# A change to a kernel

A Trainium2 kernel in raw Bass. Each change is traced through the code before it is run; then its result is given, and at the end why.

## The inputs

From the reference program:

~~~python
D_MODEL = 2048
BATCH = 1
SEQ = 256
DEPTH = 1
N_ATTN_HEADS = 8
HEAD_DIM = 128
D_ATTN = N_ATTN_HEADS * HEAD_DIM
D_CONV = D_MODEL - D_ATTN
D_MIX = D_ATTN + D_CONV
D_IN = 3 * D_ATTN + 2 * D_CONV
DILATED_BRANCHES = ((128, 1), (512, 4), (2048, 16))
BLK = 128
CONV_WIDTH = 31
D_FF = ((-(-8 * D_MODEL // 3) + 255) // 256) * 256
D_PLE = 256
EPS = 1e-6
kernel_name = "hymba_dilated_attn_conformer_conv_hybrid"
_drawn_inputs = setup_inputs
def setup_inputs(seed: int = 0) -> dict:
    key = jax.random.key(seed)
    ks = jax.random.split(key, 20)
    def nrm(k, shape, scale):
        return jax.random.normal(k, shape, jnp.float32) * scale
    def gain(k, n):
        return 1.0 + 0.02 * jax.random.normal(k, (DEPTH, n), jnp.float32)
    return {
        "x": nrm(ks[0], (BATCH, SEQ, D_MODEL), 1.0),
        "p": nrm(ks[1], (DEPTH, BATCH, SEQ, D_PLE), 1.0),
        "g_mix": gain(ks[2], D_MODEL),
        "w_in": nrm(ks[3], (DEPTH, D_MODEL, D_IN), D_MODEL ** -0.5),
        "w_dw": nrm(ks[4], (DEPTH, CONV_WIDTH, 1, D_CONV), CONV_WIDTH ** -0.5),
        "b_dw": nrm(ks[5], (DEPTH, D_CONV), 0.02),
        "g_conv_ln": gain(ks[6], D_CONV),
        "b_conv_ln": nrm(ks[7], (DEPTH, D_CONV), 0.02),
        "w_out": nrm(ks[8], (DEPTH, D_MIX, D_MODEL), D_MIX ** -0.5),
        "g_ffn": gain(ks[9], D_MODEL),
        "w_gate": nrm(ks[10], (DEPTH, D_MODEL, D_FF), D_MODEL ** -0.5),
        "w_up": nrm(ks[11], (DEPTH, D_MODEL, D_FF), D_MODEL ** -0.5),
        "w_down": nrm(ks[12], (DEPTH, D_FF, D_MODEL), D_FF ** -0.5),
        "g_ple": gain(ks[13], D_MODEL),
        "w_pgate": nrm(ks[14], (DEPTH, D_MODEL, D_MODEL), D_MODEL ** -0.5),
        "b_pgate": nrm(ks[15], (DEPTH, D_MODEL), 0.02),
        "w_ple": nrm(ks[16], (DEPTH, D_PLE, D_MODEL), D_PLE ** -0.5),
        "g_final": 1.0 + 0.02 * jax.random.normal(ks[17], (D_MODEL,), jnp.float32),
    }
def setup_inputs(seed=0):
    import zlib
    import numpy as np
    out = dict(_drawn_inputs(seed))
    spreads = {}
    factors = {'g_mix': 5.547,
     'b_dw': 10.19,
     'g_conv_ln': 18.975,
     'b_conv_ln': 19.963,
     'g_ffn': 4.358,
     'g_ple': 64.0,
     'b_pgate': 64.0,
     'g_final': 8.0}
    for name, (base, spread) in spreads.items():
        noise = np.random.default_rng([zlib.crc32(name.encode()), seed]).standard_normal(out[name].shape)
        drawn = base * np.exp(spread * noise) if base else spread * noise
        out[name] = __import__('jax').numpy.asarray(drawn.astype(out[name].dtype))
    for name, factor in factors.items():
        out[name] = (out[name] * factor).astype(out[name].dtype)
    return out
~~~

## The kernel

This version passes the check below. Parts that the changes do not touch are left out, as marked.

~~~python
import concourse.bass as bass
from concourse import mybir
from contextlib import ExitStack
F32 = mybir.dt.float32
F32R = mybir.dt.float32r
I32 = mybir.dt.int32
ALU = mybir.AluOpType
ACT = mybir.ActivationFunctionType
AX = mybir.AxisListType
P = 128
T = 256
TT = T // P
D = 2048
KC = D // P
NP = 512
HEADS, DH = 8, 128
D_ATTN = HEADS * DH
D_CONV = D - D_ATTN
CC = D_CONV // P
TAPS = 31
PAD = TAPS - 1
D_FF = 5632
FP = D_FF // NP
D_PLE = 256
EPS = 1e-6
SCALE = float(DH) ** -0.5
NEG = -1e30
# ... lines 28 to 33 stand in the diff
FFN0 = WO_C + 16
LOOP0 = FFN0 + 16
LOOPS = FP - 1
PER_LOOP = 24
PLE0 = LOOP0 + PER_LOOP * LOOPS
# ... lines 39 to 41 left out
WARM_UPS = (6, 1, 3)
RAW = 4
SLOTS = 4
AHEAD = SLOTS
LAST = END - 8
LAST_PIECES = [(0, slice(0, NP)), (1, slice(0, NP // 2)), (1, slice(NP // 2, NP))]
# ... lines 48 to 58 left out
CONV_STEPS = [(18, 48), (48, 84)]
CONV_OPS = 4 * (TAPS - 1)
MEAN_AT, VAR_AT, SPREAD_AT = 85, 88, 89
G_MIX, G_FFN, G_PLE, B_DW, G_LN, B_LN, N_PAR = 0, 16, 32, 48, 56, 64, 72
def by_pool(m):
    return m < POOL_UNTIL and (m % 4 == 3 or m % 2 == 1 and m >= POOL_HALF)
def lo_count(m, it=0):
    return sum(by_pool(i) == by_pool(m) for i in range(m + 1)) + PER_LOOP * it
def taps_done(g, m):
    first, end = CONV_STEPS[g]
# ... lines 69 to 75 left out
def hybrid_decoder_layer(nc, x, p, g_mix, w_in, w_dw, b_dw, g_conv_ln, b_conv_ln, w_out, g_ffn,
                         w_gate, w_up, w_down, g_ple, w_pgate, b_pgate, w_ple, g_final, out):
    x_rows = x[0].rearrange("(t p) d -> p t d", p=P)
# ... lines 79 to 82 left out
    w_in_v, w_out_v, w_gate_v, w_up_v = by_rows(w_in), by_rows(w_out), by_rows(w_gate), by_rows(w_up)
    w_down_v, w_pgate_v, w_ple_v = by_rows(w_down), by_rows(w_pgate), by_rows(w_ple)
    with ExitStack() as ctx:
        def sb(name, shape, dt=F32):
            return ctx.enter_context(nc.sbuf_tensor(name, shape, dt))
        def sem(name):
            return ctx.enter_context(nc.semaphore(name))
        w_raw = sb("w_raw", [P, RAW, 4, NP])
        w_hi = sb("w_hi", [P, SLOTS, 2, NP], F32R)
        w_lo = sb("w_lo", [P, SLOTS, 2, NP], F32R)
        nT_hi = sb("nT_hi", [P, KC, T], F32R)
        nT_lo = sb("nT_lo", [P, KC, T], F32R)
        oT_hi = sb("oT_hi", [P, KC, T], F32R)
        oT_lo = sb("oT_lo", [P, KC, T], F32R)
        pleT_hi = sb("pleT_hi", [P, 2, T], F32R)
        pleT_lo = sb("pleT_lo", [P, 2, T], F32R)
        h = sb("h", [P, TT, D])
        ident = sb("ident", [P, P])
        mean_w = sb("mean_w", [P, P])
        par = sb("par", [P, N_PAR])
        taps = sb("taps", [P, CC, 32])
        rb = sb("rb", [P, T])
        count = sb("count", [P, 384])
# ... lines 106 to 137 left out
        p_raw = part(6384, TT, D_PLE)
        taps_raw = part(6896, D_CONV)
        par_raw = part(7920, P)
# ... lines 141 to 143 left out
        pw = part(2048, TT, D)
        b_rows = part(6144, D)
        gf_rows = part(8192, D)
        ps = [ctx.enter_context(nc.psum_tensor(f"ps{i}", [P, NP], F32)) for i in range(8)]
        LOW = [(ps[0], ps[1]), (ps[2], ps[3])]
        HIGH = [(ps[4], ps[5]), (ps[6], ps[7])]
        PLE_BANKS = [LOW[0], LOW[1], HIGH[1], LOW[0]]
        SCORES_BANK, LN_BANK = ps[4], ps[5]
        def values_bank(hd):
            return SCORES_BANK if hd in (5, 7) else ps[7]
        def conv_sum(c):
            if c < 6:
                bank = ps[4] if c < 2 else ps[5]
                return bank[:, (c % 2) * T:(c % 2 + 1) * T]
# ... lines 158 to 163 stand in the diff
        def slot_of(m):
            if LAST <= m < LAST + 4:
                return spare_hi[:, m - LAST], spare_lo[:, m - LAST]
            return w_hi[:, m % SLOTS], w_lo[:, m % SLOTS]
        def slot_free(engine, m, it=0):
            if LAST <= m < LAST + 4:
                engine.wait_ge(half_done, PG0)
            elif m >= LAST + 4:
                engine.wait_ge(half_done, m - 2 * SLOTS + 1)
# ... lines 173 to 179 stand in the diff
        hi_ready, lo_ready, lo_ready_pool = sem("hi_ready"), sem("lo_ready"), sem("lo_ready_pool")
        half_done = sem("half_done")
        panel_read = sem("panel_read")
        consts_ready, ident_ready, pad_ready, dist_ready = sem("consts_ready"), sem("ident_ready"), sem("pad_ready"), sem("dist_ready")
        par_turned, par_ready = sem("par_turned"), sem("par_ready")
        small_turned, taps_ready, pleT_hi_ready, pleT_ready = sem("small_turned"), sem("taps_ready"), sem("pleT_hi_ready"), sem("pleT_ready")
        mask_step = sem("mask_step")
        hT_done, nT_hi_ready, nT_ready = sem("hT_done"), sem("nT_hi_ready"), sem("nT_ready")
        sq_ready, sum_ready, msq_ready, rstd_ready = sem("sq_ready"), sem("sum_ready"), sem("msq_ready"), sem("rstd_ready")
        rb_spread, rb_ready, q_scale_ready = sem("rb_spread"), sem("rb_ready"), sem("q_scale_ready")
        gate_c_ready, u_ready = sem("gate_c_ready"), sem("u_ready")
        conv_step, tap0_ready, conv_added = sem("conv_step"), sem("tap0_ready"), sem("conv_added")
        mean_ready, centered, dev_squared, dev_added, var_ready = sem("mean_ready"), sem("centered"), sem("dev_squared"), sem("dev_added"), sem("var_ready")
        ln_spread, ln_scaled, ln_silu, convT_hi_ready, convT_ready = sem("ln_spread"), sem("ln_scaled"), sem("ln_silu"), sem("convT_hi_ready"), sem("convT_ready")
        scores_ready, masked_ready, ntop_ready, exp_ready = sem("scores_ready"), sem("masked_ready"), sem("ntop_ready"), sem("exp_ready")
        den_ready, rden_ready, prob_ready = sem("den_ready"), sem("rden_ready"), sem("prob_ready")
        probT_turned, probT_ready, o_done, oT_hi_ready, oT_ready = sem("probT_turned"), sem("probT_ready"), sem("o_done"), sem("oT_hi_ready"), sem("oT_ready")
        h_ready = sem("h_ready")
        table_loaded = sem("table_loaded")
        swish_ready, act_ready, actT_turned, actT_hi_ready, actT_ready = sem("swish_ready"), sem("act_ready"), sem("actT_turned"), sem("actT_hi_ready"), sem("actT_ready")
        pw_ready, gate_in, gate_p_ready, gated = sem("pw_ready"), sem("gate_in"), sem("gate_p_ready"), sem("gated")
        hg_ready, hg_last_ready, y_left_ready, y_right_ready, last_done = sem("hg_ready"), sem("hg_last_ready"), sem("y_left_ready"), sem("y_right_ready"), sem("last_done")
# ... lines 202 to 208 stand in the diff
                        sp.wait_ge(lo_ready, lo_count(last - 1))
# ... lines 210 to 231 stand in the diff
                        sp.dma_start(taps_raw[0:TAPS, :], w_dw[0, :, 0, :]).then_inc(small_loaded, 16)
                        sp.dma_start(p_raw[:, :, :], p_rows).then_inc(small_loaded, 16)
                    load(n, w_in_v[:, 4 * k:4 * k + 4, column:column + NP])
                    n += 1
            for blocks in ((0,), (1,), (2, 3)):
                for c in range(4):
                    for k in blocks:
                        load(n, w_out_v[:, 4 * k:4 * k + 4, c * NP:(c + 1) * NP])
                        n += 1
            for w in (w_gate_v, w_up_v):
                for k in range(4):
                    load(n, w[:, 4 * k:4 * k + 4, 0:NP])
                    n += 1
            sp.wait_ge(convT_ready, 2)
            sp.wait_ge(oT_ready, HEADS)
            sp.dma_start(b_rows, b_pgate[0].partition_broadcast(P)).then_inc(rows_loaded, 16)
            sp.dma_start(gf_rows, g_final.partition_broadcast(P)).then_inc(rows_loaded, 16)
# ... lines 249 to 255 left out
            for c in range(2):
                load(n, w_ple_v[:, :, 2 * c * NP:2 * (c + 1) * NP],
                     dst=w_raw[:, n % RAW].rearrange("p (k f) n -> p k (f n)", f=2))
# ... lines 259 to 266 left out
            for i, (t, right, cols) in enumerate(OUT_PIECES):
                sp.wait_ge(y_right_ready if right else y_left_ready, i // 2 + 1)
                sp.dma_start(out_rows[:, t, cols], h[:, t, cols]).then_inc(out_stored[i], 16)
            for stored in out_stored:
                sp.wait_ge(stored, 16)
        @block.gpsimd
        def _(pool):
            nc.gpsimd.memset(ident[:, :], 0.0).then_inc(ident_ready, 1)
# ... lines 275 to 277 left out
            nc.gpsimd.affine_select(out=ident[:, :], in_=ident[:, :], compare_op=ALU.not_equal, fill=1.0,
# ... lines 279 to 282 left out
            def root(norm, order, tiles=slice(0, TT)):
# ... lines 284 to 286 left out
                nc.gpsimd.tensor_tensor(rstd[:, norm, tiles], msq[:, norm, tiles], power[:, tiles], ALU.pow).then_inc(rstd_ready, 1)
            def split_lo(m):
                pool.wait_ge(hi_ready, m + 1)
                slot_free(pool, m)
                rows = slice(2 * (m % 2), 2 * (m % 2) + 2)
# ... lines 292 to 298 stand in the diff
                    nc.gpsimd.tensor_tensor(group_sum[:, :, :], conv[:, 0:2], conv[:, 2:4], ALU.add).then_inc(conv_added, 1)
                    pool.wait_ge(conv_added, 1)
                    nc.gpsimd.tensor_tensor(group_sum[:, 0], group_sum[:, 0], group_sum[:, 1], ALU.add).then_inc(conv_added, 1)
                if m == AHEAD + MEAN_AT - 2:
                    pool.wait_ge(conv_step, 2 * CONV_OPS)
# ... lines 304 to 306 left out
                if m == AHEAD + MEAN_AT + 2:
                    root(4, 1)
                if m == AHEAD + MEAN_AT:
# ... lines 310 to 319 left out
            for c in range(3):
                pool.wait_ge(sq_ready, 8 * 3 + 2 * (c + 1))
                for t in range(TT):
                    cols = slice(c * NP, (c + 1) * NP)
                    nc.gpsimd.tensor_tensor(h[:, t, cols], h[:, t, cols], gf_rows[:, cols], ALU.mult).then_inc(hg_ready, 1)
            for t in range(TT):
                root(3, 4 + t, slice(t, t + 1))
# ... lines 327 to 336 stand in the diff
            squares = [0]
            def sum_squares(norm, c):
                for t in range(TT):
                    square(norm, t, c, slice(c * NP, (c + 1) * NP))
            def square(norm, t, at, cols):
                if squares[0]:
                    sc.wait_ge(sq_ready, squares[0])
# ... lines 344 to 356 stand in the diff
                    sc.wait_ge(probT_turned, hd - 1)
                for lo, hi, t in ((0, P, 0), (P, 384, 1)):
                    ins = nc.scalar.activation(prob[:, hd % 2, lo:hi], masked[:, hd % 2, lo:hi], ACT.Exp,
                                               scale=q_scale[:, t:t + 1], bias=ntop[:, hd, t:t + 1])
                ins.then_inc(exp_ready, 1)
            def divide(hd):
                sc.wait_ge(rden_ready, hd + 1)
                for lo, hi, t in ((0, P, 0), (P, 384, 1)):
                    ins = nc.scalar.activation(prob[:, hd % 2, lo:hi], prob[:, hd % 2, lo:hi], ACT.Copy,
                                               scale=rden[:, hd, t:t + 1])
                ins.then_inc(prob_ready, 1)
            sc.dma_start(par_raw[0:KC, :], g_mix[0].rearrange("(r c) -> r c", c=P)).then_inc(par_loaded, 16)
# ... lines 369 to 380 stand in the diff
                if IN_PANELS[q] == "q1":
                    sc.wait_ge(scores_ready, 4)
                for b in range(2):
                    bank = pair_of(q)[b]
                    if kind == "v":
                        ins = nc.scalar.activation(v_sb[:, b, g * NP:(g + 1) * NP], bank[:, :], ACT.Copy, scale=rstd[:, 0, b:b + 1])
                    else:
# ... lines 388 to 401 stand in the diff
                for g in range(2):
                    if m == CONV_STEPS[g][0]:
                        sc.wait_ge(u_ready, g + 1)
                        sc.wait_ge(pad_ready, 1)
# ... lines 406 to 411 stand in the diff
                        ins.then_inc(tap0_ready, 1)
                    if m == 16 * (g + 1):
                        sc.wait_ge(panel_read, 2 * g + 2)
                        nc.scalar.activation(gate_c[:, :, :], gate_c[:, :, :], ACT.Sigmoid).then_inc(gate_c_ready, 1)
                for hd in range(HEADS):
# ... lines 417 to 420 left out
                    if m == TURN_AT[hd] + 1:
# ... lines 422 to 424 left out
                        nc.scalar.activation(probT[:, hd % 4], ps[6][:, 0:384], ACT.Copy).then_inc(probT_ready, 1)
                    if m == VALUES_AT[hd] + 1:
                        sc.wait_ge(o_done, hd + 1)
                        nc.scalar.activation(oT_hi[:, hd], values_bank(hd)[:, 0:T], ACT.Copy).then_inc(oT_hi_ready, 1)
# ... lines 429 to 438 left out
                if m in (SPREAD_AT + 1, SPREAD_AT + 2):
                    first = 4 * (m - SPREAD_AT - 1)
                    for c in range(first, first + 4):
                        if c % 2 == 0:
                            sc.wait_ge(ln_scaled, c // 2 + 1)
                        nc.scalar.activation(conv[:, c], conv[:, c], ACT.Silu, scale=par[:, G_LN + c:G_LN + c + 1],
                                             bias=par[:, B_LN + c:B_LN + c + 1]).then_inc(ln_silu, 1)
                if m == SPREAD_AT + 3:
                    for i in range(2):
                        sc.wait_ge(ln_silu, 4 * i + 4)
                        nc.scalar.activation(oT_hi[:, HEADS + 4 * i:HEADS + 4 * i + 4], conv[:, 4 * i:4 * i + 4],
                                             ACT.Copy).then_inc(convT_hi_ready, 1)
# ... lines 451 to 484 left out
            for m in range(PLE0, END):
                if m == PLE0 + 1:
                    act_hi(LOOPS)
                for c in {PLE0 + 1: (0,), PLE0 + 2: (1,), PLE0 + 4: (2, 3)}.get(m, ()):
                    sc.wait_ge(half_done, PLE0 + (2 if c < 2 else 4))
# ... lines 490 to 506 left out
            for i, (t, cols) in enumerate(LAST_PIECES):
# ... lines 508 to 510 left out
                square(3, t, 3 + cols.start * 2 // NP, slice(3 * NP + cols.start, 3 * NP + cols.stop))
                if cols.stop == NP:
                    sc.wait_ge(rstd_ready, 5 + t)
                    for tile, right, out_cols in OUT_PIECES:
                        if tile == t and right:
                            sc.wait_ge(hg_ready, 6)
                            sc.wait_ge(hg_last_ready, i + 1)
                            nc.scalar.activation(h[:, t, out_cols], h[:, t, out_cols], ACT.Identity,
                                                 scale=rstd[:, 3, t:t + 1]).then_inc(y_right_ready, 1)
        @block.vector
        def _(ve):
            def split_lo(m, it=0):
                ve.wait_ge(hi_ready, m + 1 + PER_LOOP * it)
                slot_free(ve, m, it)
# ... lines 525 to 539 stand in the diff
                ve.wait_ge(sum_ready, norm + 1)
                nc.vector.tensor_scalar(msq[:, norm], msq[:, norm], 1.0 / D, EPS, ALU.mult, ALU.add).then_inc(msq_ready, 1)
            def along_tokens(n):
                return rb[:, :].unsqueeze(1).broadcast_to([P, n, T])
            def add_panel(q, c, done, it=0):
                ve.wait_ge(half_done, done + PER_LOOP * it)
                for t in range(TT):
                    cols = slice(c * NP, (c + 1) * NP)
                    ins = nc.vector.tensor_tensor(h[:, t, cols], pair_of(q)[t][:, :], h[:, t, cols], ALU.add)
                ins.then_inc(panel_read, 1)
            def conv_ops(m):
                for g, (first, end) in enumerate(CONV_STEPS):
                    if first <= m < end:
                        for i in range(taps_done(g, m), taps_done(g, m + 1)):
# ... lines 554 to 558 left out
                            dst = conv[:, c] if tap == TAPS - 1 else conv_sum(c)
# ... lines 560 to 562 left out
            def mask_steps(m):
# ... lines 564 to 573 left out
                if m == 7:
                    ve.wait_ge(mask_step, 5)
                    nc.vector.scalar_tensor_tensor(count[:, :], dist, 0.0, branches, ALU.is_ge, ALU.mult).then_inc(mask_step, 1)
                    ve.wait_ge(mask_step, 6)
                    nc.vector.tensor_scalar(mask[:, :], count[:, :], 0.0, NEG, ALU.is_equal, ALU.mult).then_inc(mask_step, 1)
            def row_max(hd):
# ... lines 580 to 585 left out
                for lo, hi, t in ((0, P, 0), (P, 384, 1)):
                    ins = nc.vector.tensor_tensor_reduce(
                        out=masked[:, hd % 2, lo:hi], in0=SCORES_BANK[:, lo:hi], in1=mask[:, lo:hi],
                        scale=1.0, scalar=3 * NEG, op0=ALU.add, op1=ALU.max, accum_out=top[:, hd, t:t + 1])
                ins.then_inc(masked_ready, 1)
                ve.wait_ge(masked_ready, hd + 1)
                nc.vector.scalar_tensor_tensor(ntop[:, hd], top[:, hd], -1.0, q_scale[:, :], ALU.mult, ALU.mult).then_inc(ntop_ready, 1)
            def normalise(hd):
                ve.wait_ge(exp_ready, hd + 1)
                for lo, hi, t in ((0, P, 0), (P, 384, 1)):
                    ins = nc.vector.tensor_tensor_reduce(
                        out=prob[:, hd % 2, lo:hi], in0=prob[:, hd % 2, lo:hi], in1=count[:, lo:hi],
                        scale=1.0, scalar=0.0, op0=ALU.mult, op1=ALU.add, accum_out=den[:, hd, t:t + 1])
                ins.then_inc(den_ready, 1)
                ve.wait_ge(den_ready, hd + 1)
                nc.vector.reciprocal(rden[:, hd], den[:, hd]).then_inc(rden_ready, 1)
# ... lines 602 to 608 stand in the diff
                    ve.wait_ge(scores_ready, 4)
                if name == "cg1":
                    ve.wait_ge(u_ready, 1)
                for b in range(2):
                    dst = {"k": kT[:, 2 * b:2 * b + 2], "cg": gate_c[:, 2 * b:2 * b + 2],
                           "cv": u[:, 4 * g + 2 * b:4 * g + 2 * b + 2, PAD:PAD + T]}[kind]
                    ins = nc.vector.tensor_tensor(dst, pair_of(q)[b][:, :].rearrange("p (c t) -> p c t", c=2), along_tokens(2), ALU.mult)
                ins.then_inc(panel_read, 1)
# ... lines 617 to 648 stand in the diff
                for g in range(2):
                    if m == 16 * (g + 1) + 1:
                        ve.wait_ge(gate_c_ready, g + 1)
                        ve.wait_ge(panel_read, 2 * g + 2)
                        nc.vector.tensor_tensor(u[:, 4 * g:4 * g + 4, PAD:PAD + T], u[:, 4 * g:4 * g + 4, PAD:PAD + T],
                                                gate_c[:, :, :], ALU.mult).then_inc(u_ready, 1)
                for hd in range(HEADS):
# ... lines 656 to 659 left out
                    if m == VALUES_AT[hd] + (2 if hd < HEADS - 1 else 1):
                        ve.wait_ge(oT_hi_ready, hd + 1)
                        nc.vector.tensor_tensor(oT_lo[:, hd], values_bank(hd)[:, 0:T], oT_hi[:, hd].bitcast(F32), ALU.subtract).then_inc(oT_ready, 1)
# ... lines 663 to 675 left out
            def ln_steps(m):
                def wide(tokens):
                    return tokens.unsqueeze(1).broadcast_to([P, 2, T])
                if m == MEAN_AT:
                    ve.wait_ge(mean_ready, 1)
                    for i in range(4):
                        c = slice(2 * i, 2 * i + 2)
                        nc.vector.tensor_tensor(conv[:, c], conv[:, c], wide(LN_BANK[:, 0:T]), ALU.subtract).then_inc(centered, 1)
                if m == VAR_AT:
                    ve.wait_ge(var_ready, 1)
                    nc.vector.tensor_scalar(msq[:, 4], LN_BANK[:, 0:TT], EPS, None, ALU.add).then_inc(msq_ready, 1)
# ... lines 687 to 767 left out
            def last_gated(i):
# ... lines 769 to 771 left out
                nc.vector.tensor_tensor(gate_p[:, t, cols], gate_p[:, t, cols], pw[:, t, h_cols], ALU.mult).then_inc(gated, 1)
                ve.wait_ge(gated, 6 + i + 1)
                nc.vector.tensor_tensor(h[:, t, h_cols], h[:, t, h_cols], gate_p[:, t, cols], ALU.add).then_inc(h_ready, 1)
            def last_gain(i):
# ... lines 776 to 778 left out
                nc.vector.tensor_tensor(h[:, t, h_cols], h[:, t, h_cols], gf_rows[:, h_cols], ALU.mult).then_inc(hg_last_ready, 1)
            ve.wait_ge(h_ready, 3)
            for i, (t, cols) in enumerate(LAST_PIECES):
# ... lines 782 to 791 left out
                nc.vector.tensor_scalar(msq[:, 3, t:t + 1], msq[:, 3, t:t + 1], 1.0 / D, EPS, ALU.mult, ALU.add).then_inc(msq_ready, 1)
# ... lines 793 to 795 left out
                for tile, right, out_cols in OUT_PIECES:
                    if tile == t and not right:
                        nc.vector.tensor_scalar(h[:, t, out_cols], h[:, t, out_cols], rstd[:, 3, t:t + 1], None, ALU.mult).then_inc(y_left_ready, 1)
        @block.tensor
        def _(pe):
            def arrived(m, it=0):
                pe.wait_ge(lo_ready_pool if by_pool(m) else lo_ready, lo_count(m, it))
            def tokens_by_columns(m, banks, x_hi, x_lo, first, last, it=0):
                arrived(m, it)
                s = m % SLOTS
                for k in range(2):
                    for t in range(TT):
                        rows = slice(t * P, (t + 1) * P)
                        start, stop = first and k == 0, last and k == 1
                        nc.tensor.matmul(banks[t][:, :], x_hi[:, k, rows], w_hi[:, s, k], start=start, stop=False)
# ... lines 811 to 816 stand in the diff
                for k in range(2):
                    for c in range(4):
                        dst = banks[c // 2][:, (c % 2) * T:(c % 2 + 1) * T]
                        cols = slice(c * P, (c + 1) * P)
                        start, stop = first and k == 0 and c % 2 == 0, last and k == 1
                        nc.tensor.matmul(dst, w_hi[:, s, k, cols], x_hi[:, k], start=start, stop=False, skip_group_check=True)
                        nc.tensor.matmul(dst, w_hi[:, s, k, cols], x_lo[:, k], start=False, stop=False, skip_group_check=True)
                        ins = nc.tensor.matmul(dst, w_lo[:, s, k, cols], x_hi[:, k], start=False, stop=stop, skip_group_check=True)
                ins.then_inc(half_done, 1)
            def turn(src, c, banks, chunks=range(4)):
                for k in chunks:
                    for t in range(TT):
                        at = (k % 2) * T + t * P
                        ins = nc.tensor.transpose(banks[k // 2][:, at:at + P], src[:, t, c * NP + k * P:c * NP + (k + 1) * P], ident[:, :])
                return ins
            def turn_h(norm, c, banks):
                turn(h, c, banks).then_inc(hT_done, 1)
# ... lines 834 to 850 left out
            def values(hd):
# ... lines 852 to 859 left out
                cols = slice(hd * DH, (hd + 1) * DH)
# ... lines 861 to 863 left out
            def spread(norm, bank, at):
                for t in range(TT):
                    ins = nc.tensor.matmul(bank[:, at + t * P:at + (t + 1) * P], rstd[:, norm, t:t + 1].broadcast_to([P, P]),
                                           ident[:, :], start=True, stop=True)
                return ins
            def before(m):
                if m == 0:
# ... lines 871 to 908 stand in the diff
                    if m == TURN_AT[hd]:
                        turn_probs(hd)
                    if m == VALUES_AT[hd]:
                        values(hd)
                if m == MEAN_AT:
# ... lines 914 to 918 left out
                if m == VAR_AT:
                    pe.wait_ge(dev_added, 3)
                    for t in range(TT):
# ... lines 922 to 934 left out
                for c in range(4):
                    if m == WO_C + 4 * (c + 1) + 2:
                        pe.wait_ge(panel_read, Q_WO_C + c + 1)
                        pe.wait_ge(nT_ready, 4 + c)
                        turn_h(1, c, HIGH[0])
                    if m == FFN0 + 2 * c:
                        pe.wait_ge(nT_ready, 4 + c + 1)
            def turn_last(c):
                pe.wait_ge(panel_read, Q_DOWN_LAST + c + 1)
                if c:
                    pe.wait_ge(nT_ready, 8 + c)
                else:
                    pe.wait_ge(pw_ready, 4)
                turn_h(2, c, LOW[0])
            def turn_act(j):
                pe.wait_ge(act_ready, j + 1)
                pe.wait_ge(panel_read, Q_DOWN - 1 + 4 * j)
                turn(act, 0, HIGH[0]).then_inc(actT_turned, 1)
            def warm_up(times):
                for _ in range(times):
                    nc.tensor.matmul(ps[7][:, 0:P], mean_w[:, :], mean_w[:, :], start=True, stop=True)
            pe.wait_ge(consts_ready, 1)
            warm_up(WARM_UPS[0])
            pe.wait_ge(ident_ready, 2)
            pe.wait_ge(par_loaded, 16)
# ... lines 960 to 967 stand in the diff
                product(m, pair_of(q), nT_hi[:, rows], nT_lo[:, rows], k == 0, k == 7)
            for q0, start, halves, k0 in ((Q_WO_A, WO_A, 2, 0), (Q_WO_B, WO_B, 2, 4), (Q_WO_C, WO_C, 4, HEADS)):
                for c in range(4):
                    for k in range(halves):
                        m = start + halves * c + k
# ... lines 973 to 975 left out
                        rows = slice(k0 + 2 * k, k0 + 2 * k + 2)
                        tokens_by_columns(m, pair_of(q0 + c), oT_hi[:, rows], oT_lo[:, rows], k == 0, k == halves - 1)
            for m in range(FFN0, LOOP0):
# ... lines 979 to 982 left out
                rows = slice(2 * k, 2 * k + 2)
                tokens_by_columns(m, LOW[(m - FFN0) // 8], nT_hi[:, rows], nT_lo[:, rows], k == 0, k == 7)
            with pe.Fori(0, LOOPS) as it:
                pe.wait_ge(swish_ready, it + 1)
                for k in range(8):
                    if k == 2:
                        turn_act(it)
                    rows = slice(2 * k, 2 * k + 2)
                    tokens_by_columns(LOOP0 + k, LOW[0], nT_hi[:, rows], nT_lo[:, rows], k == 0, k == 7, it)
                pe.wait_ge(act_ready, it + 1)
                for k in range(8):
                    rows = slice(2 * k, 2 * k + 2)
                    tokens_by_columns(LOOP0 + 8 + k, LOW[1], nT_hi[:, rows], nT_lo[:, rows], k == 0, k == 7, it)
                pe.wait_ge(actT_ready, it + 1)
                for c in range(4):
                    pe.wait_ge(panel_read, Q_DOWN + c - 1 + 4 * it)
                    for k in range(2):
                        rows = slice(2 * k, 2 * k + 2)
                        tokens_by_columns(LOOP0 + 16 + 2 * c + k, pair_of(Q_DOWN + c), oT_hi[:, rows], oT_lo[:, rows], k == 0, k == 1, it)
            for c in range(2):
# ... lines 1003 to 1007 left out
                for k in range(2):
                    m = PLE0 + 2 * c + k
                    arrived(m)
                    for f in range(2):
                        if c == 1 and k == 0 and f == 1:
                            pe.wait_ge(pw_ready, 1)
                        for t in range(TT):
                            rows = slice(t * P, (t + 1) * P)
                            dst = PLE_BANKS[2 * c + f][t][:, :]
# ... lines 1017 to 1021 left out
            for c in range(4):
# ... lines 1023 to 1025 left out
                for k in range(2):
                    if k == 0 and c >= 2:
                        turn_last(c - 2)
                    rows = slice(2 * k, 2 * k + 2)
                    tokens_by_columns(DOWN0 + 2 * c + k, pair_of(Q_DOWN_LAST + c), oT_hi[:, rows], oT_lo[:, rows], k == 0, k == 1)
            for c in range(3):
# ... lines 1032 to 1035 left out
                for k in range(8):
# ... lines 1037 to 1040 left out
                    rows = slice(2 * k, 2 * k + 2)
                    tokens_by_columns(PG0 + 8 * c + k, pair_of(Q_PG + c), nT_hi[:, rows], nT_lo[:, rows], k == 0, k == 7)
            pe.wait_ge(gate_in, 4)
            for i, (t, cols) in enumerate(LAST_PIECES):
                for m in range(LAST, END):
# ... lines 1046 to 1048 left out
                    for k in range(2):
                        row = 2 * (m - LAST) + k
                        dst, tok = last_banks[i][:, cols], slice(t * P, (t + 1) * P)
# ... lines 1052 to 1071 left out
~~~

## The check

Each version is built for the chip and then run in the instruction-level simulator with its race detector on. The run must end, and the outputs must be finite and agree with the reference within bounds. A version can fail by a data race, a semaphore race, a deadlock, NaN or inf, wrong values, a read of memory that it has not written, or a refusal by the build. The simulator fills memory that was never written with NaN and refuses most reads of bytes that still belong to an earlier tile.

## Change 1, to the kernel above

~~~diff
--- before.py
+++ after.py
@@ -28,6 +28,10 @@
 IN0 = 0
 IN_PANELS = ["cv0", "cg0", "cv1", "cg1", "q0", "k0", "v0", "q1", "k1", "v1"]
 IN_COLUMN = {"q": 0, "k": D_ATTN, "v": 2 * D_ATTN, "cv": 3 * D_ATTN, "cg": 3 * D_ATTN + D_CONV}
+PAIRED = 16
+VALUE_COLUMN, GATE_COLUMN = IN_COLUMN["cv"], IN_COLUMN["cg"]
+X_TURN_AT = {1: 2, 2: 5, 3: 9}
+SMALL_AT, RB_AT = 10, 15
 WO_A = IN0 + 8 * len(IN_PANELS)
 WO_B = WO_A + 8
 WO_C = WO_B + 8
@@ -158,6 +162,8 @@
             return conv[:, c]
         last_banks = [HIGH[1][0], HIGH[1][1], LOW[1][0]]
         def pair_of(q):
+            if q == 2:
+                return HIGH[1]
             return LOW[q % 2] if q < Q_DOWN else HIGH[q % 2]
         spare_hi = oT_hi[:, :, :].rearrange("p (s k a) t -> p s k (a t)", k=2, a=2)
         spare_lo = oT_lo[:, :, :].rearrange("p (s k a) t -> p s k (a t)", k=2, a=2)
@@ -173,7 +179,11 @@
             elif m >= SLOTS:
                 engine.wait_ge(half_done, m - SLOTS + 1 + PER_LOOP * it)
         raw_ready = [sem(f"raw_ready{i}") for i in range(RAW)]
-        raw_first, x_first, hT_first, nT_hi_first, nT_first = sem("raw_first"), sem("x_first"), sem("hT_first"), sem("nT_hi_first"), sem("nT_first")
+        raw_first = [sem(f"raw_first{i}") for i in range(4)]
+        raw_value = [sem(f"raw_value{i}") for i in range(RAW)]
+        raw_gate = [sem(f"raw_gate{i}") for i in range(RAW)]
+        x_first, hT_first, nT_hi_first, nT_first = sem("x_first"), sem("hT_first"), sem("nT_hi_first"), sem("nT_first")
+        hi_first, lo_first = sem("hi_first"), sem("lo_first")
         x_loaded = [sem(f"x_loaded{i}") for i in range(4)]
         par_loaded, small_loaded, rows_loaded = sem("par_loaded"), sem("small_loaded"), sem("rows_loaded")
         out_stored = [sem(f"out_stored{i}") for i in range(len(OUT_PIECES))]
@@ -202,7 +212,7 @@
         block = ctx.enter_context(nc.Block())
         @block.sync
         def _(sp):
-            def load(n, src, it=0, dst=None):
+            def slot_split(n, it=0):
                 if n >= RAW:
                     last = 2 * (n - RAW) + 1
                     if by_pool(last):
@@ -210,22 +220,33 @@
                         sp.wait_ge(lo_ready_pool, lo_count(last))
                     else:
                         sp.wait_ge(lo_ready, lo_count(last, it))
+            def load(n, src, it=0, dst=None):
+                slot_split(n, it)
                 sp.dma_start(w_raw[:, n % RAW] if dst is None else dst, src).then_inc(raw_ready[n % RAW], 16)
-            n = 0
-            for panel in IN_PANELS:
+            def load_x(at, count, x_sem):
+                sp.dma_start(h[:, :, at:at + count], x_rows[:, :, at:at + count]).then_inc(x_sem, 16)
+            def load_value(n):
+                slot_split(n)
+                sp.dma_start(w_raw[:, n % RAW, 0:2], w_in_v[:, 2 * n:2 * n + 2, VALUE_COLUMN:VALUE_COLUMN + NP]).then_inc(raw_value[n % RAW], 16)
+            def load_gate(n):
+                sp.dma_start(w_raw[:, n % RAW, 2:4], w_in_v[:, 2 * n:2 * n + 2, GATE_COLUMN:GATE_COLUMN + NP]).then_inc(raw_gate[n % RAW], 16)
+            load_x(0, NP // 2, x_first)
+            for i, column in enumerate((VALUE_COLUMN, VALUE_COLUMN, GATE_COLUMN, GATE_COLUMN)):
+                sp.dma_start(w_raw[:, 0, i], w_in_v[:, i % 2, column:column + NP]).then_inc(raw_first[i], 16)
+            load_x(NP // 2, NP // 2, x_loaded[0])
+            load_value(1)
+            load_x(NP, NP, x_loaded[1])
+            load_gate(1)
+            for n in range(2, PAIRED // 2):
+                load_value(n)
+                load_gate(n)
+                if n in (2, 4):
+                    load_x((n // 2 + 1) * NP, NP, x_loaded[n // 2 + 1])
+            n = PAIRED // 2
+            for panel in IN_PANELS[2:]:
                 column = IN_COLUMN[panel[:-1]] + NP * int(panel[-1])
                 for k in range(4):
-                    if n == 0:
-                        for rows, cols, x_sem, w_sem in ((slice(0, 2), slice(0, NP // 2), x_first, raw_first),
-                                                         (slice(2, 4), slice(NP // 2, NP), x_loaded[0], raw_ready[0])):
-                            sp.dma_start(h[:, :, cols], x_rows[:, :, cols]).then_inc(x_sem, 16)
-                            sp.dma_start(w_raw[:, 0, rows], w_in_v[:, rows, column:column + NP]).then_inc(w_sem, 16)
-                        n += 1
-                        continue
-                    if n < 4:
-                        cols = slice(n * NP, (n + 1) * NP)
-                        sp.dma_start(h[:, :, cols], x_rows[:, :, cols]).then_inc(x_loaded[n], 16)
-                    if n == 4:
+                    if n == PAIRED // 2:
                         for at, v, rows in ((G_FFN, g_ffn, KC), (G_PLE, g_ple, KC), (B_DW, b_dw, CC),
                                             (G_LN, g_conv_ln, CC), (B_LN, b_conv_ln, CC)):
                             sp.dma_start(par_raw[at:at + rows, :], v[0].rearrange("(r c) -> r c", c=P)).then_inc(small_loaded, 16)
@@ -292,7 +313,7 @@
                 nc.gpsimd.tensor_tensor(w_lo[:, m % SLOTS], w_raw[:, (m // 2) % RAW, rows],
                                         w_hi[:, m % SLOTS].bitcast(F32), ALU.subtract).then_inc(lo_ready_pool, 1)
             for m in filter(by_pool, range(POOL_UNTIL)):
-                if m == AHEAD + 7:
+                if m == AHEAD + 15:
                     root(0, 0)
                 if m == AHEAD + 51:
                     pool.wait_ge(conv_step, CONV_OPS)
@@ -327,10 +348,10 @@
         @block.scalar
         def _(sc):
             def split_hi(m, it=0):
-                if m == 0:
-                    sc.wait_ge(raw_first, 16)
+                if m < PAIRED:
+                    sc.wait_ge((raw_gate if m % 2 else raw_value)[(m // 2) % RAW], 16 * (m // 2 // RAW + 1) - (16 if m // 2 % RAW == 0 else 0))
                 else:
-                    sc.wait_ge(raw_ready[(m // 2) % RAW], 16 * (m // 2 // RAW + 1) + 48 * it)
+                    sc.wait_ge(raw_ready[(m // 2) % RAW], 16 * (m // 2 // RAW + 1 - PAIRED // 2 // RAW) + 48 * it)
                 slot_free(sc, m, it)
                 rows = slice(2 * (m % 2), 2 * (m % 2) + 2)
                 nc.scalar.activation(slot_of(m)[0], w_raw[:, (m // 2) % RAW, rows], ACT.Copy).then_inc(hi_ready, 1)
@@ -344,13 +365,20 @@
                 nc.scalar.activation(junk[:, 0:cols.stop - cols.start], h[:, t, cols], ACT.Square,
                                      accum_out=sq[:, norm, t, at:at + 1]).then_inc(sq_ready, 1)
                 squares[0] += 1
+            def split_hi_first(m, k):
+                sc.wait_ge(raw_first[2 * m + k], 16)
+                ins = nc.scalar.activation(w_hi[:, m, k], w_raw[:, 0, 2 * m + k], ACT.Copy)
+                ins.then_inc(hi_ready if k else hi_first, 1)
+            def gain_hi_first(k):
+                sc.wait_ge(hT_first, 1)
+                nc.scalar.activation(nT_hi[:, k], HIGH[0][0][:, k * T:(k + 1) * T], ACT.Identity,
+                                     scale=par[:, G_MIX + k:G_MIX + k + 1]).then_inc(nT_hi_first, 1)
             def gain_hi(norm, g_at, c, banks, chunks=range(4)):
-                first = chunks == range(2)
-                sc.wait_ge(hT_first if first else hT_done, 4 * norm + c + 1)
+                sc.wait_ge(hT_done, 4 * norm + c + 1)
                 for k in chunks:
                     ins = nc.scalar.activation(nT_hi[:, 4 * c + k], banks[k // 2][:, (k % 2) * T:(k % 2 + 1) * T],
                                                ACT.Identity, scale=par[:, g_at + 4 * c + k:g_at + 4 * c + k + 1])
-                ins.then_inc(nT_hi_first if first else nT_hi_ready, 1)
+                ins.then_inc(nT_hi_ready, 1)
             def exps(hd):
                 sc.wait_ge(ntop_ready, hd + 1)
                 if hd >= 2:
@@ -369,12 +397,14 @@
             sc.wait_ge(consts_ready, 2)
             nc.scalar.activation(warm[:, :], power[:, :], ACT.Copy).then_inc(table_loaded, 1)
             sc.wait_ge(par_ready, 1)
-            for m in range(AHEAD):
-                if m < 2:
-                    gain_hi(0, G_MIX, 0, HIGH[0], range(2 * m, 2 * m + 2))
+            for k in range(2):
+                gain_hi_first(k)
+                split_hi_first(0, k)
+            for k in range(2):
+                split_hi_first(1, k)
+            gain_hi(0, G_MIX, 0, HIGH[0], range(2, 4))
+            for m in range(2, AHEAD):
                 split_hi(m)
-                if m == 2:
-                    gain_hi(0, G_MIX, 1, HIGH[1])
             def take_panel(q):
                 kind, g = IN_PANELS[q][0], int(IN_PANELS[q][-1])
                 sc.wait_ge(half_done, 8 * (q + 1))
@@ -388,14 +418,16 @@
                         ins = nc.scalar.activation(qT[:, 2 * b:2 * b + 2], bank[:, :].rearrange("p (c t) -> p c t", c=2), ACT.Copy)
                 ins.then_inc(panel_read, 1)
             def step(m):
-                for c in range(2, 4):
-                    if m == 2 * c - 2:
+                for c in range(1, 4):
+                    if m == X_TURN_AT[c]:
                         gain_hi(0, G_MIX, c, HIGH[c % 2])
-                if m in (1, 3, 5, 6):
-                    sum_squares(0, m // 2)
-                if m == 6:
+                    if m == X_TURN_AT[c] + 2:
+                        sum_squares(0, c)
+                if m == 1:
+                    sum_squares(0, 0)
+                if m == SMALL_AT:
                     sc.wait_ge(small_turned, 1)
-                    nc.scalar.activation(pleT_hi[:, :, :], ps[3][:, :].rearrange("p (k t) -> p k t", k=2),
+                    nc.scalar.activation(pleT_hi[:, :, :], ps[5][:, :].rearrange("p (k t) -> p k t", k=2),
                                          ACT.Copy).then_inc(pleT_hi_ready, 1)
                 if 8 < m <= WO_A and m % 8 == 0 and IN_PANELS[m // 8 - 1] in ("q0", "q1", "v1"):
                     take_panel(m // 8 - 1)
@@ -406,6 +438,8 @@
                         sc.wait_ge(taps_ready, 1)
                         if g:
                             sc.wait_ge(conv_step, CONV_OPS)
+                        else:
+                            sc.wait_ge(pleT_ready, 1)
                         for c in range(4 * g, 4 * g + 4):
                             ins = nc.scalar.activation(conv_sum(c), u[:, c, 0:T], ACT.Identity, scale=taps[:, c, 0:1],
                                                        bias=par[:, B_DW + c:B_DW + c + 1])
@@ -525,15 +559,25 @@
                 rows = slice(2 * (m % 2), 2 * (m % 2) + 2)
                 hi, lo = slot_of(m)
                 nc.vector.tensor_tensor(lo, w_raw[:, (m // 2) % RAW, rows], hi.bitcast(F32), ALU.subtract).then_inc(lo_ready, 1)
+            def split_lo_first(m, k):
+                if k:
+                    ve.wait_ge(hi_ready, m + 1)
+                else:
+                    ve.wait_ge(hi_first, m + 1)
+                nc.vector.tensor_tensor(w_lo[:, m, k], w_raw[:, 0, 2 * m + k], w_hi[:, m, k].bitcast(F32),
+                                        ALU.subtract).then_inc(lo_ready if k else lo_first, 1)
+            def gain_lo_first(k):
+                ve.wait_ge(nT_hi_first, k + 1)
+                nc.vector.scalar_tensor_tensor(nT_lo[:, k], HIGH[0][0][:, k * T:(k + 1) * T], par[:, G_MIX + k:G_MIX + k + 1],
+                                               nT_hi[:, k].bitcast(F32), ALU.mult, ALU.subtract).then_inc(nT_first, 1)
             def gain_lo(norm, g_at, c, banks, chunks=range(4)):
-                first = chunks == range(2)
-                ve.wait_ge(nT_hi_first if first else nT_hi_ready, 4 * norm + c + 1)
+                ve.wait_ge(nT_hi_ready, 4 * norm + c + 1)
                 for k in chunks:
                     ins = nc.vector.scalar_tensor_tensor(
                         nT_lo[:, 4 * c + k], banks[k // 2][:, (k % 2) * T:(k % 2 + 1) * T],
                         par[:, g_at + 4 * c + k:g_at + 4 * c + k + 1], nT_hi[:, 4 * c + k].bitcast(F32),
                         ALU.mult, ALU.subtract)
-                ins.then_inc(nT_first if first else nT_ready, 1)
+                ins.then_inc(nT_ready, 1)
             def mean_square(norm, order):
                 ve.wait_ge(sq_ready, 8 * (norm + 1))
                 nc.vector.reduce_sum(msq[:, norm], sq[:, norm, :, 0:4], axis=AX.X).then_inc(sum_ready, 1)
@@ -602,7 +646,7 @@
             def take_panel(q):
                 name = IN_PANELS[q]
                 kind, g = name[:-1], int(name[-1])
-                ve.wait_ge(half_done, 8 * (q + 1))
+                ve.wait_ge(half_done, PAIRED - 1 if q == 0 else 8 * (q + 1))
                 if q == 0:
                     ve.wait_ge(rb_ready, 1)
                 if name == "k1":
@@ -617,32 +661,34 @@
             ve.wait_ge(par_turned, 1)
             nc.vector.tensor_copy(par[:, 0:KC], ps[3][:, 0:KC]).then_inc(par_ready, 1)
             ve.wait_ge(par_ready, 1)
-            for m in range(AHEAD):
-                if m < 2:
-                    gain_lo(0, G_MIX, 0, HIGH[0], range(2 * m, 2 * m + 2))
+            for k in range(2):
+                gain_lo_first(k)
+                split_lo_first(0, k)
+            for k in range(2):
+                split_lo_first(1, k)
+            gain_lo(0, G_MIX, 0, HIGH[0], range(2, 4))
+            for m in range(2, AHEAD):
                 if not by_pool(m):
                     split_lo(m)
-                if m == 2:
-                    gain_lo(0, G_MIX, 1, HIGH[1])
             def step(m):
-                for c in range(2, 4):
-                    if m == 2 * c - 2:
+                for c in range(1, 4):
+                    if m == X_TURN_AT[c]:
                         gain_lo(0, G_MIX, c, HIGH[c % 2])
-                if m == 6:
+                if m == SMALL_AT:
                     ve.wait_ge(small_turned, 1)
-                    nc.vector.tensor_copy(taps[:, :, 0:TAPS], ps[2][:, 0:CC * 32].rearrange("p (c k) -> p c k", k=32)[:, :, 0:TAPS])
-                    nc.vector.tensor_copy(par[:, KC:N_PAR], ps[2][:, T + KC:T + N_PAR]).then_inc(taps_ready, 1)
+                    nc.vector.tensor_copy(taps[:, :, 0:TAPS], ps[4][:, 0:CC * 32].rearrange("p (c k) -> p c k", k=32)[:, :, 0:TAPS])
+                    nc.vector.tensor_copy(par[:, KC:N_PAR], ps[4][:, T + KC:T + N_PAR]).then_inc(taps_ready, 1)
                     ve.wait_ge(pleT_hi_ready, 1)
-                    nc.vector.tensor_tensor(pleT_lo[:, :, :], ps[3][:, :].rearrange("p (k t) -> p k t", k=2),
+                    nc.vector.tensor_tensor(pleT_lo[:, :, :], ps[5][:, :].rearrange("p (k t) -> p k t", k=2),
                                             pleT_hi[:, :, :].bitcast(F32), ALU.subtract).then_inc(pleT_ready, 1)
-                if m == 7:
+                if m == X_TURN_AT[3] + 3:
                     mean_square(0, 0)
                 mask_steps(m)
-                if m == 9:
+                if m == RB_AT:
                     ve.wait_ge(rb_spread, 1)
                     nc.vector.tensor_scalar(q_scale[:, :], rstd[:, 0], SCALE, None, ALU.mult).then_inc(q_scale_ready, 1)
                     nc.vector.tensor_copy(rb[:, :], ps[6][:, 0:T]).then_inc(rb_ready, 1)
-                if m == 10:
+                if m == PAIRED:
                     take_panel(0)
                 if 8 < m <= WO_A and m % 8 == 0 and IN_PANELS[m // 8 - 1][0] in "ck":
                     take_panel(m // 8 - 1)
@@ -811,6 +857,21 @@
                         nc.tensor.matmul(banks[t][:, :], x_hi[:, k, rows], w_lo[:, s, k], start=False, stop=False)
                         ins = nc.tensor.matmul(banks[t][:, :], x_lo[:, k, rows], w_hi[:, s, k], start=False, stop=stop)
                 ins.then_inc(half_done, 1)
+            def first_column(m, k):
+                def column(w_part, x_part, opens):
+                    for c in range(4):
+                        ins = nc.tensor.matmul(LOW[m][c // 2][:, (c % 2) * T:(c % 2 + 1) * T], w_part[:, m, k, c * P:(c + 1) * P], x_part[:, k],
+                                               start=opens and k == 0 and c % 2 == 0, stop=False, skip_group_check=True)
+                    return ins
+                pe.wait_ge(hi_ready if k else hi_first, m + 1)
+                pe.wait_ge(nT_hi_first, k + 1)
+                column(w_hi, nT_hi, True)
+                pe.wait_ge(nT_first, k + 1)
+                column(w_hi, nT_lo, False)
+                pe.wait_ge(lo_ready if k else lo_first, m + 1)
+                ins = column(w_lo, nT_hi, False)
+                if k:
+                    ins.then_inc(half_done, 1)
             def columns_by_tokens(m, banks, x_hi, x_lo, first, last):
                 arrived(m)
                 s = m % SLOTS
@@ -871,38 +932,35 @@
                     warm_up(WARM_UPS[1])
                     pe.wait_ge(x_first, 16)
                     turn(h, 0, HIGH[0], range(2)).then_inc(hT_first, 1)
+                    warm_up(WARM_UPS[2])
+                if m == 1:
+                    pe.wait_ge(par_ready, 1)
                     pe.wait_ge(x_loaded[0], 16)
                     turn(h, 0, HIGH[0], range(2, 4)).then_inc(hT_done, 1)
-                    warm_up(WARM_UPS[2])
-                    pe.wait_ge(nT_first, 1)
-                if m == 1:
-                    pe.wait_ge(nT_ready, 1)
-                for c in {1: (1,), 2: (2,), 4: (3,)}.get(m, ()):
-                    pe.wait_ge(x_loaded[c], 16)
-                    if c >= 2:
-                        pe.wait_ge(nT_ready, c - 1)
-                    turn_h(0, c, HIGH[c % 2])
-                if m == 6:
+                for c in range(1, 4):
+                    if m == X_TURN_AT[c]:
+                        pe.wait_ge(x_loaded[c], 16)
+                        if c >= 2:
+                            pe.wait_ge(nT_ready, c - 1)
+                        turn_h(0, c, HIGH[c % 2])
+                if m == SMALL_AT:
                     pe.wait_ge(small_loaded, 16 * 7)
-                    pe.wait_ge(par_ready, 1)
+                    pe.wait_ge(nT_ready, 3)
                     for c in range(CC):
-                        nc.tensor.transpose(ps[2][:, c * 32:c * 32 + TAPS], taps_raw[0:TAPS, c * P:(c + 1) * P], ident[0:TAPS, 0:TAPS])
-                    nc.tensor.transpose(ps[2][:, T:T + N_PAR], par_raw[0:N_PAR, :], ident[0:N_PAR, 0:N_PAR])
+                        nc.tensor.transpose(ps[4][:, c * 32:c * 32 + TAPS], taps_raw[0:TAPS, c * P:(c + 1) * P], ident[0:TAPS, 0:TAPS])
+                    nc.tensor.transpose(ps[4][:, T:T + N_PAR], par_raw[0:N_PAR, :], ident[0:N_PAR, 0:N_PAR])
                     for k in range(2):
                         for t in range(TT):
                             at = k * T + t * P
-                            ins = nc.tensor.transpose(ps[3][:, at:at + P], p_raw[:, t, k * P:(k + 1) * P], ident[:, :])
+                            ins = nc.tensor.transpose(ps[5][:, at:at + P], p_raw[:, t, k * P:(k + 1) * P], ident[:, :])
                     ins.then_inc(small_turned, 1)
-                if 2 <= m < 8 and m % 2 == 0:
-                    pe.wait_ge(nT_ready, m // 2 + 1)
-                if m == 9:
+                if 2 <= m < PAIRED and m % 2 == 0:
+                    pe.wait_ge(nT_ready, m // 4 + 1)
+                if m == RB_AT:
                     pe.wait_ge(rstd_ready, 1)
                     spread(0, ps[6], 0).then_inc(rb_spread, 1)
-                if m == 10:
+                if m == PAIRED:
                     pe.wait_ge(rb_ready, 1)
-                if m == 8:
-                    pe.wait_ge(taps_ready, 1)
-                    pe.wait_ge(pleT_ready, 1)
                 for hd in range(HEADS):
                     if m == SCORES_AT[hd]:
                         scores(hd)
@@ -960,8 +1018,12 @@
             nc.tensor.transpose(ps[3][:, 0:KC], par_raw[0:KC, :], ident[0:KC, 0:KC]).then_inc(par_turned, 1)
             for m in range(IN0, WO_A):
                 before(m)
-                q, k = m // 8, m % 8
-                if k == 0 and q >= 2:
+                if m < 2:
+                    for k in range(2):
+                        first_column(m, k)
+                    continue
+                q, k = (m // 8, m % 8) if m >= PAIRED else (m % 2, m // 2)
+                if k == 0 and q >= 3:
                     pe.wait_ge(panel_read, q - 1)
                 product = tokens_by_columns if IN_PANELS[q][0] == "v" else columns_by_tokens
                 rows = slice(2 * k, 2 * k + 2)
~~~

### Trace

1. Hunks in order.
- Constants: `PAIRED`=16, `X_TURN_AT`, `SMALL_AT`=10, `RB_AT`=15.
- `pair_of(2)` becomes HIGH[1] (ps6, ps7).
- Semaphores: `raw_first` x4, `raw_value` x4, `raw_gate` x4, `hi_first`, `lo_first`.
- sync: x and cv0/cg0 loads interleaved in `w_raw`.
- gpsimd: `root(0, 0)` moves to m=19.
- scalar: new `split_hi` waits, `split_hi_first`, `gain_hi_first`, new step numbers, `pleT_hi` from ps5, a `pleT_ready` wait before tap 0.
- vector: the matching lo functions, `take_panel(0)` at 16, taps from ps4.
- tensor: `first_column`, new `before`, panels 0 and 1 interleaved.

2. Weight layout. `load_value(n)` puts rows 2n, 2n+1 of the value columns into `w_raw[:, n % 4, 0:2]`, and `load_gate(n)` fills 2:4. `split_hi(m)` takes rows 2*(m%2): m=6 is value of n=3, m=7 its gate. The tensor loop has q=m%2, k=m//2, so m=7 gives q=1, k=3 and nT rows 6:8. These agree. For n=0, `raw_first[2m+k]` covers `w_raw[:, 0, 2m+k]`, with i=0,1 value and 2,3 gate. Matches.

3. Raw semaphore values. n=1: 16. n=4: 16*2-16=16, the first increment of `raw_value[0]`. n=5: 32. n=7: 32. From n=8 on, `raw_ready[0]` needs 16*(2+1-2)=16, its first. Loop trips add 12 loads over four semaphores, 48 each. Counts close.

4. Reuse of raw slots. `load_value(4)` waits in `slot_split` for lo of m=1, `lo_ready`>=2, provided by the k=1 instructions of `split_lo_first`. n=5: last=3 is on the pool, so both lo(2) and pool lo(3) are awaited. `load_gate` has no wait of its own but follows `load_value(n)` on the same issuing queue, whose wait covered both halves. A second increment of the same semaphore is issued only after the first was consumed, so no semaphore race.

5. First splits. Scalar: `hi_first` 1, `hi_ready` 1, `hi_first` 2, `hi_ready` 2, then m=2 gives 3. Vector waits m+1 on the matching one. Tensor `first_column(1, 1)` waits `hi_ready`>=2, `nT_hi_first`>=2, `nT_first`>=2, `lo_ready`>=2. Each has a producer. m=3 goes to the pool. `POOL_HALF` is in an omitted line; split 1 on vector assumes it is above 1.

6. Can the prologue deadlock? Scalar's `gain_hi(..., range(2, 4))` waits `hT_done`>=1, issued at tensor `before(1)` after `first_column(0, *)`. That column needs only the gains and splits of m=0, which precede on both engines. No cycle.

7. Accumulation. `first_column(0, 0)` starts on c=0 and c=2 (ps0, ps1); c=1 and c=3 find bits cleared and overwrite; everything later adds. For m=1 ps2 and ps3 are opened likewise. ps3 held the parameter transpose; `before(1)` waits `par_ready`. m=2 has k=1, so no start. Interleaved panels sit in different banks. The skill's PSUM page supports two column groups with one first flag per bank. Closes.

8. x transposes. c=1 at m=2 to ps6/7; c=2 at m=5 to ps4/5, waiting `nT_ready`>=1 and, through `nT_first`, the first-chunk reads; c=3 at m=9, waiting 2. Readers: m=4 waits 2 (chunk rows 4:6), m=8 waits 3, m=12 waits 4. Scalar and vector gain at steps 2, 5, 9. Squares at steps 1, 4, 7, 11 give 8 before vector's `mean_square` at 12. x[2] and x[3] are issued after n=2 and n=4; the latter needs only lo(1). Closes.

9. Small transposes at m=10 wait `small_loaded`>=112, seven DMAs issued at n=8 ahead of that load's own wait. They overwrite ps4/ps5 after `nT_ready`>=3, the last reader of c=2. Scalar reads ps5, vector reads ps4, then vector waits `pleT_hi_ready`. Next writer of ps4/ps5 is tap 0 at step 18, after `taps_ready` and `pleT_ready`. The removed tensor waits at m=8 protected ps2/ps3, no longer used here; the order to the late pleT reads passes through scalar's `pleT_ready` wait and its later `hi_ready` increments. Closes.

10. rstd chain. Pool handles 3, 7, 11, 15, then at 19 does `root` before its split. Split 15 needs `half_done`>=12. The root needs vector step 12. Tensor `before(15)` waits `rstd_ready`, spreads into ps6 (c=3 reads ended by `nT_ready`>=4 at m=12), and m=16 waits `rb_ready` before HIGH[1] opens. Scalar's split 19 waits `half_done` 16, which depends on the root, not on split 19. No cycle.

11. Panels. Vector at step 16 waits 15 for cv0 (m=14 is its last), then 16 for cg0; `panel_read` becomes 2. Tensor q=3 waits 2 before reopening LOW[1]; q=4 waits 3 for LOW[0]; q=2 needs none as HIGH[1] is its own. Scalar step 16 waits `panel_read` 2, available. Closes.

12. Is ps4 shared by two engines in the prologue? `gain_hi_first(1)` waits only `hT_first`>=1, reading `HIGH[0][0][:, T:2T]`, while `gain_lo_first(0)` may read columns 0:T after `nT_hi_first`>=1. Nothing orders the two. The skill's PSUM page counts read against read from two engines in one bank and quadrant as a collision on silicon. Both are reads, so no value depends on the order. Between them scalar has `split_hi_first(0, 0)`, a 512-element activation that also waits for a DMA, longer than vector's 256-element gain, so actual overlap is unlikely though not excluded. Tensor's simultaneous writes go to ps7 or ps0/ps1, never ps4. This stays an open risk: it fails only if unordered reads of a bank count as a conflict.

13. Weighing. Every count, slot, bank reuse and wait chain closes. The riskiest new access is the read pair on ps4 of step 12; no write takes part, and scalar's intervening split separates them in time, but no semaphore does. The forecast is a pass, with a PSUM bank conflict as the main alternative.

Verdict before the run: it passes the check (chance of passing: 68 in 100).

### Result

The version failed with a data race.

~~~text
PsumBankConflict: PSUM bank conflict (core 0): DVE READ(ps4) and the earlier Activation READ(ps4) both use PSUM bank 4, partitions 0-31, and nothing orders them: the earlier instruction is Activation instruction #5 and engine DVE is only synchronized with Activation instructions through #3.
Prior Instruction I-568 : ACT Activation wait:S[hT_first]>=1 out=[dt.float32r@nT_hi_set+256:[[4096, 128], [1, 256]]] in=[dt.float32@ps4_set+256:[[512, 128], [1, 256]], 0, dt.float32@par_set+1:[[72, 128], [1, 1]], 0] func=ActivationFunctionType.Identity  update:S[nT_hi_first]++1
Current Instruction I-1573 : DVE TensorScalarPtr wait:S[nT_hi_first]>=1 out=[dt.float32r@nT_lo_set:[[4096, 128], [1, 256]]] in=[dt.float32@ps4_set:[[512, 128], [1, 256]], dt.float32@par_set:[[72, 128], [1, 1]], dt.float32@nT_hi_set:[[4096, 128], [1, 256]]] op0=AluOpType.mult reverse0=False op1=AluOpType.subtract reverse1=False apply_transpose=False is_tensor_scalar_addr=False is_scalar_tensor_tensor=True is_tensor_tensor_scan=False negate_second_output=False  update:S[nT_first]++1
~~~

## Trying a fix

Step 12 names this fault: Activation #5 (I-568, `ps4_set+256`) is `gain_hi_first(1)`, DVE's I-1573 is `gain_lo_first(0)`, ordered only through Activation #3. The second Scalar read must wait for `nT_first`>=1; delaying Vector instead would discard the change's per-chunk start.

~~~diff
--- before.py
+++ after.py
@@ -371,5 +371,5 @@
                 ins.then_inc(hi_ready if k else hi_first, 1)
             def gain_hi_first(k):
-                sc.wait_ge(hT_first, 1)
+                sc.wait_ge(nT_first if k else hT_first, 1)
                 nc.scalar.activation(nT_hi[:, k], HIGH[0][0][:, k * T:(k + 1) * T], ACT.Identity,
                                      scale=par[:, G_MIX + k:G_MIX + k + 1]).then_inc(nT_hi_first, 1)
~~~

The reads of ps4 now alternate: Scalar 0, Vector 0, Scalar 1, Vector 1. Vector's first gain needs only `nT_hi_first`>=1, so no cycle forms, and its second `nT_first` increment follows the new wait. Scalar already waited for `hT_first`. The chunks 2 and 3 gains use ps5, ordered by `nT_hi_ready`. The remaining risk is a second fault hidden by this early one, in the moved bank uses or in left-out schedule lines. Chance of passing: 84 in 100.

The patched version passed the check.

The run confirms that one wait cures the race; the patched version was not run on a chip. It gives up the overlap of ScalarE's second gain with VectorE's first. "would discard the change's per-chunk start" says too much: with VectorE delayed, VectorE's first gain, and the split behind it, would lose their early start. ScalarE would still raise `nT_hi_first` per half, and `first_column(0, 0)` could start its first product. Another place to mend is the bank: k=1 could use ps6, free until m=2.

## Why change 1 failed

The rule, on the Trainium skill's PSUM page, is that two engines may not use one bank × quadrant at once, reads against reads and disjoint columns included. Before the change `nT_hi_first` was raised after both ScalarE reads, and ScalarE's next gain read ps5.

On a chip an overlap raises `PSUM_COLLISION` and corrupts reads. The split between ScalarE's two gains makes overlap uncertain on any one run (not run), but nothing excludes it.

The trace in hindsight. Step 12 found the exact pair and then set it aside: "Both are reads, so no value depends on the order." The page it cited says the opposite: colliding readers mostly get wrong data, and ScalarE-read with VectorE-read raised the error in every execute measured. It also weighed likely timing, "actual overlap is unlikely", although the question is whether anything orders the two, and it had itself written "Nothing orders the two." Step 13 then forecast a pass. The patched version supplies the missing order with `nT_first`, a semaphore that the change already raised once per half.

Step 8 says c=2 at m=5 waits `nT_ready`>=1 "and, through `nT_first`, the first-chunk reads"; `nT_first` was awaited earlier, by `first_column`, so the closure holds.

To carry over. When a change replaces one semaphore increment that followed several reads of a PSUM tile by an increment after each read, check that the halves of a PSUM tile read by ScalarE and VectorE are in different banks or different quadrants, or that each read is ordered against the other engine's next one; two reads of one bank × quadrant count.
